# A change to a kernel

A Trainium2 kernel in Tile. Each change is traced through the code before it is run; then its result is given, and at the end why.

## The inputs

From the reference program:

~~~python
D_MODEL = 1024
BATCH = 1
SEQ = 512
DEPTH = 2
GRID_W = 64
CTX_LEN = 256
N_HEADS = 8
N_KV_HEADS = 2
HEAD_DIM = 64
Q_GROUP = N_HEADS // N_KV_HEADS
WINDOW = 128
ATTN_BLOCK = 128
ROPE_THETA = 10000.0
D_SSM = D_MODEL // 2
SSM_GROUP = 16
N_SSM_GROUPS = D_SSM // SSM_GROUP
SSM_STATE = 64
N_EXPERT_GROUPS = 4
EXPERTS_PER_GROUP = 8
N_EXPERTS = N_EXPERT_GROUPS * EXPERTS_PER_GROUP
TOP_K = 2
D_EXPERT = D_MODEL // 2
MOE_BLOCK = 128
Q_W = N_HEADS * HEAD_DIM
KV_W = N_KV_HEADS * HEAD_DIM
D_IN = Q_W + 2 * KV_W + D_SSM + 2 * D_MODEL
EPS = 1e-6
NEG_INF = -1e30
F32 = jnp.float32
kernel_name = 'hybrid_s5_swa_hmoe_prefix'
_drawn_inputs = setup_inputs
def setup_inputs(seed: int = 0) -> dict:
    key = jax.random.key(seed)
    ks = iter(jax.random.split(key, 40))
    nrm = lambda shape: jax.random.normal(next(ks), shape, F32)
    L2 = (DEPTH, 2, N_SSM_GROUPS)
    return {
        'x': nrm((BATCH, SEQ, D_MODEL)),
        'c': nrm((BATCH, D_MODEL)),
        'ctx': nrm((BATCH, CTX_LEN, D_MODEL)),
        'c_ctx': nrm((D_MODEL,)),
        'w_mod': nrm((DEPTH, D_MODEL, 6 * D_MODEL)) * (0.5 * D_MODEL ** -0.5),
        'b_mod': nrm((DEPTH, 6 * D_MODEL)) * 0.01,
        'g_norm1': 1.0 + 0.01 * nrm((DEPTH, D_MODEL)),
        'g_norm2': 1.0 + 0.01 * nrm((DEPTH, D_MODEL)),
        'w_in': nrm((DEPTH, D_MODEL, D_IN)) * D_MODEL ** -0.5,
        'attn_sink': 0.1 * nrm((DEPTH, N_HEADS)),
        'ssm_lam_re': -0.5 + 0.01 * nrm(L2 + (SSM_STATE,)),
        'ssm_lam_im': jnp.pi * jnp.arange(SSM_STATE, dtype=F32) + 0.01 * nrm(L2 + (SSM_STATE,)),
        'ssm_log_dt': jax.random.uniform(next(ks), L2, F32, minval=math.log(1e-3), maxval=math.log(1e-1)),
        'ssm_b_re': nrm(L2 + (SSM_STATE, SSM_GROUP)) * (2 * SSM_GROUP) ** -0.5,
        'ssm_b_im': nrm(L2 + (SSM_STATE, SSM_GROUP)) * (2 * SSM_GROUP) ** -0.5,
        'ssm_c_re': nrm(L2 + (SSM_GROUP, SSM_STATE)) * SSM_STATE ** -0.5,
        'ssm_c_im': nrm(L2 + (SSM_GROUP, SSM_STATE)) * SSM_STATE ** -0.5,
        'ssm_d': nrm((DEPTH, D_SSM)),
        'w_glu': nrm((DEPTH, D_SSM, D_SSM)) * D_SSM ** -0.5,
        'w_br_attn': nrm((DEPTH, Q_W, D_MODEL)) * Q_W ** -0.5,
        'w_br_ssm': nrm((DEPTH, D_SSM, D_MODEL)) * D_SSM ** -0.5,
        'w_out': nrm((DEPTH, D_MODEL, D_MODEL)) * D_MODEL ** -0.5,
        'w_router_group': nrm((DEPTH, D_MODEL, N_EXPERT_GROUPS)) * D_MODEL ** -0.5,
        'w_router_expert': nrm((DEPTH, D_MODEL, N_EXPERTS)) * D_MODEL ** -0.5,
        'w_exp_gate': nrm((DEPTH, N_EXPERTS, D_MODEL, D_EXPERT)) * D_MODEL ** -0.5,
        'w_exp_up': nrm((DEPTH, N_EXPERTS, D_MODEL, D_EXPERT)) * D_MODEL ** -0.5,
        'w_exp_down': nrm((DEPTH, N_EXPERTS, D_EXPERT, D_MODEL)) * D_EXPERT ** -0.5,
        'g_final': 1.0 + 0.01 * nrm((D_MODEL,)),
    }
def setup_inputs(seed=0):
    import zlib
    import numpy as np
    out = dict(_drawn_inputs(seed))
    spreads = {}
    factors = {'b_mod': 3.569,
     'g_norm1': 8.0,
     'g_norm2': 4.457,
     'attn_sink': 8.0,
     'ssm_lam_re': 8.0,
     'ssm_lam_im': 3.062,
     'ssm_log_dt': 3.433,
     'ssm_b_re': 3.676,
     'ssm_b_im': 3.594,
     'ssm_c_re': 3.769,
     'ssm_c_im': 4.125,
     'g_final': 6.238}
    for name, (base, spread) in spreads.items():
        noise = np.random.default_rng([zlib.crc32(name.encode()), seed]).standard_normal(out[name].shape)
        drawn = base * np.exp(spread * noise) if base else spread * noise
        out[name] = __import__('jax').numpy.asarray(drawn.astype(out[name].dtype))
    for name, factor in factors.items():
        out[name] = (out[name] * factor).astype(out[name].dtype)
    return out
~~~

## The kernel

This version passes the check below. Parts that the changes do not touch are left out, as marked.

~~~python
import math
from contextlib import ExitStack
import concourse.bass as bass
import concourse.tile as tile
from concourse import mybir
from concourse.bass import ds
F32 = mybir.dt.float32
F32R = mybir.dt.float32r
BF = mybir.dt.bfloat16
I32 = mybir.dt.int32
AF = mybir.ActivationFunctionType
OP = mybir.AluOpType
AX = mybir.AxisListType
ET = mybir.EngineType
D = 1024
S_LAT = 512
S_CTX = 256
NT = 6
DEPTH = 2
# ... lines 20 to 43 left out
O_U, O_K, O_V, O_Q, O_GS, O_GA = 0, 512, 640, 768, 1280, 2304
# ... lines 45 to 76 left out
def rope_table(np):
# ... lines 78 to 80 left out
    for rc, pos in enumerate((t // 64, t % 64)):
        a = f[:, None] * pos[None, :]
        o[0, :, rc, :] = np.cos(a)
        o[1, :, rc, 0] = -np.sin(a)
        o[1, :, rc, 1] = np.sin(a)
# ... lines 86 to 92 stand in the diff
        for i, f in enumerate(lst):
            items.append(((i + 0.5) / len(lst), n, i, f))
    for _, _, _, f in sorted(items, key=lambda t: t[:3]):
        f()
class K:
    def __init__(self, es, tc, d, dbg=None):
# ... lines 99 to 102 left out
        self.const = ent(tc.tile_pool(name="const", bufs=1))
        self.main = ent(tc.tile_pool(name="main", bufs=1))
        self.temp = ent(tc.tile_pool(name="temp", bufs=N_TEMP))
        self.low = ent(tc.tile_pool(name="low", bufs=N_LOW))
        self.sm = ent(tc.tile_pool(name="sm", bufs=1))
        self.dram = ent(tc.tile_pool(name="scr", bufs=1, space=bass.MemoryType.DRAM))
        self.psum = ent(tc.tile_pool(name="ps", bufs=1, space=bass.MemoryType.PSUM))
    def m4(self, shape, name, dt=F32):
        return self.main.tile(shape, dt, tag="m4", name=name, bufs=N_MAIN)
    def mt(self, shape, name, dt=F32):
        return self.main.tile(shape, dt, tag="mt", name=name, bufs=N_MT)
    def mw(self, shape, name, dt=F32):
        return self.main.tile(shape, dt, tag="mw", name=name, bufs=N_MW)
    def t4(self, shape, name, dt=F32):
        return self.temp.tile(shape, dt, tag="t4", name=name)
# ... lines 118 to 124 stand in the diff
        return self.nc.sync.dma_start(out, in_)
    def st(self, out, in_):
        return self.nc.scalar.dma_start(out, in_)
    def copy(self, out, in_):
# ... lines 129 to 131 left out
        return self.nc.scalar.activation(out, in_, AF.Copy)
    def tap(self, name, ap):
        if name in self.dbg:
            self.nc.sync.dma_start(self.dbg[name], ap)
# ... lines 136 to 149 stand in the diff
        mm(ps, wh, xh, start=start, stop=False)
        mm(ps, wh, xl, start=False, stop=False)
        mm(ps, wl, xh, start=False, stop=stop)
    def setup(self):
        nc, d = self.nc, self.d
        self.cT = self.const.tile([128, 8, 2], F32, name="cT")
        self.dma(self.cT, d["cc"])
        self.c = self.const.tile([128, C_K], F32, name="ctab")
        self.dma(self.c, d["const"][:, :C_K])
        c2 = self.s2k([128, C_N - C_K], "ctab2")
        self.dma(c2, d["const"][:, C_K:])
# ... lines 161 to 170 left out
        cs = self.const.tile([128, 8, 2], F32, name="cs")
# ... lines 172 to 178 left out
    def clear_overflow(self):
        z = self.t4([128, D], "zero")
        self.nc.vector.memset(z, 0.0)
        o = self.ybuf[E_N * CAP:].rearrange("(p a) d -> p a d", p=128)
        self.dma(o, z[:, None, :].to_broadcast([128, NB_MAX * CAP // 128, D]))
    def mod(self, l):
        nc, d = self.nc, self.d
        w = d["w_mod"][l].rearrange("(p k) n -> p k n", k=8)
        md = self.dram.tile([2, 6144], F32, name=f"md{l}")
        rounds = []
        for i in range(3):
            st = {}
# ... lines 191 to 200 left out
                        nc.tensor.matmul(st["ps"][32 * q:32 * q + 32, :512], self.ccT[:, k, :], wt[q // 2][:, q % 2],
                                         start=(k == 0), stop=(k == 7))
            def end(i=i, st=st):
# ... lines 204 to 207 left out
                if i != 1:
                    p0 = 64 if i == 0 else 0
                    gr = self.s2k([128, 512], "grow")
                    for q in range(2):
                        self.dma(gr[p0 + 32 * q:p0 + 32 * q + 32],
                                 dap(d["g_norm1" if i == 0 else "g_norm2"], l * D + q * 512, [[0, 32], [1, 512]]))
                row = self.s2k([128, 512], "modrow")
                nc.vector.tensor_add(row, st["ps"][:, :512], brow)
                if i != 1:
                    nc.vector.scalar_tensor_tensor(row[p0:p0 + 64], row[p0:p0 + 64], 1.0, gr[p0:p0 + 64],
                                                   op0=OP.add, op1=OP.mult)
                for q in range(4):
                    self.st(dap(md, (i * 4 + q) * 512, [[6144, 2], [1, 512]]), row[32 * q:32 * q + 2])
            rounds.append([lambda kk=kk, part=part: part(kk) for kk in range(4)] + [end])
        return rounds, md
    def vrow(self, md, r, v, name, al=None):
# ... lines 224 to 250 stand in the diff
            pv = ps.rearrange("p (k c) -> p k c", k=4)
            if T < 2:
                cs = slice(T * 128, T * 128 + 128)
                parts = [(self.hc[0][hf][:, :, cs], self.hc[1][hf][:, :, cs], pv)]
            else:
                cs = slice((T - 2) * 128, (T - 1) * 128)
                parts = [(self.hl[0][hf * 2 + a][:, :, cs], self.hl[1][hf * 2 + a][:, :, cs], pv[:, 2 * a:2 * a + 2])
                         for a in range(2)]
            for hi, lo, src in parts:
                self.split(src, hi, lo, nc.vector)
    def xl(self, k):
# ... lines 262 to 269 stand in the diff
        if lat:
            pl = self.b1(name + "l")
            for k in range(8):
                self.mm3(pl, (wh[:, k], wl[:, k]), self.xl(k), k == 0, k == 7)
        if ctx:
            pc = self.b1(name + "c")
            for k in range(8):
                self.mm3(pc[:, :256], (wh[:, k], wl[:, k]), self.xc(k), k == 0, k == 7)
        return pl, pc
    def u_tile(self, l, m):
        nc = self.nc
        pl, pc = self.gemm(self.win(l, O_U + m * 128, "wu"), name="pu")
        ut = self.t4([128, 8, 128], "ut")
        nc.vector.tensor_copy(ut[:, :, 32:96], pl.rearrange("p (c s) -> p s c", s=8))
        cv = pc[:, :256].rearrange("p (c s) -> p s c", s=8)
        nc.scalar.activation(ut[:, :, 0:32], cv, AF.Copy)
        nc.scalar.activation(ut[:, :, 96:128], cv, AF.Copy)
        for s in range(8):
            self.st(dap(self.ud, s * 16 * 4096 + m * 8 * 128, [[128, 8], [4096, 16], [1, 128]]), ut[:, s])
    def rope(self, out, ps):
        nc = self.nc
        raw = self.s2k([128, 512], "rraw")
        nc.scalar.activation(raw, ps, AF.Copy)
        sw = self.s2k([128, 512], "rsw")
        nc.vector.stream_shuffle(sw, raw, [(i + 16) % 32 for i in range(32)])
        nc.gpsimd.tensor_mul(sw, sw, self.rt[:, 1])
        nc.vector.tensor_mul(out, ps, self.rt[:, 0])
        nc.vector.tensor_add(out, out, sw)
    def k_tile(self, l):
        pl, pc = self.gemm(self.win(l, O_K, "wk"), name="pk")
        self.kT = self.m4([128, 768], "kT")
        self.copy(self.kT[:, :256], pc[:, :256])
        self.rope(self.kT[:, 256:], pl)
    def v_tile(self, l):
        nc = self.nc
        pl, pc = self.gemm(self.win(l, O_V, "wv"), name="pv")
        vT = self.t4([128, 768], "vT")
        self.copy(vT[:, :256], pc[:, :256])
# ... lines 308 to 314 stand in the diff
    def q_tile(self, l, g, ctx_out):
        if g % 2 == 0:
            self.ql.append(self.m4([128, 2, 512], "qTl"))
        pl, pc = self.gemm(self.win(l, O_Q + g * 128, "wq"), ctx=ctx_out, name="pq")
        if ctx_out:
            self.copy(self.qc[:, g], pc[:, :256])
        self.rope(self.ql[g // 2][:, g % 2], pl)
    def attn_prep(self, l, ctx_out):
        nc = self.nc
        sink = self.sm.tile([128, 8], F32, tag="sink", name="sink")
        self.dma(sink, dap(self.d["attn_sink"], l * 8, [[0, 128], [1, 8]]))
        self.nsink = self.sm.tile([128, 8], F32, tag="nsink", name="nsink")
        nc.vector.tensor_scalar(self.nsink, sink, -1.0, None, op0=OP.mult)
    def attn_alloc(self, ctx_out):
        self.al = [self.m4([128, 2, 512], "al") for _ in range(2)]
        self.ac = self.m4([128, 4, 256], "ac") if ctx_out else None
    def attn_part(self, T, kv):
# ... lines 332 to 337 left out
        if n >= 0:
            def src(g):
                return self.ql[g // 2][:, g % 2, n * 128:n * 128 + 128]
        else:
# ... lines 342 to 348 stand in the diff
        runs = []
        i = 0
        while i < len(keys):
            j = i
            while j + 1 < len(keys) and keys[j + 1] == keys[j] + 1 and (j + 1) % 4 != 0:
                j += 1
            runs.append((i, j))
            i = j + 1
        masks = []
        if n > 0:
            masks.append((keys.index(2 + n - 1), 1))
        if 0 <= n < 3:
            masks.append((keys.index(2 + n + 1), 2))
        P = []
        for hg in range(4):
            hh = kv * 4 + hg
            ps = self.s2("pS")
# ... lines 366 to 371 left out
            for (i, mk) in masks:
                nc.tensor.matmul(ps[:, i * 128:(i + 1) * 128], self.bfc[:, 0], self.bfc[:, mk],
                                 start=False, stop=True, skip_group_check=True)
            nc.vector.tensor_reduce(st[:, 0, hg:hg + 1], ps[:, :ncol], axis=AX.X, op=OP.max, negate=True)
            nc.vector.tensor_scalar(st[:, 1, hg:hg + 1], st[:, 0, hg:hg + 1], 0.125, self.nsink[:, hh:hh + 1],
                                    op0=OP.mult, op1=OP.min)
            p = self.t4([128, 640], "P")
            nc.scalar.activation(p[:, :ncol], ps[:, :ncol], AF.Exp, scale=0.125,
                                 bias=st[:, 1, hg:hg + 1], accum_out=st[:, 2, hg:hg + 1])
            P.append(p)
        nc.vector.tensor_sub(st[:, 3], st[:, 1], self.nsink[:, kv * 4:kv * 4 + 4])
        nc.scalar.activation(st[:, 4], st[:, 3], AF.Exp)
        nc.vector.tensor_add(st[:, 3], st[:, 4], st[:, 2])
        nc.vector.reciprocal(st[:, 3], st[:, 3])
# ... lines 386 to 392 stand in the diff
            self.copy(PT, pt)
            nc.tensor.matmul(po[lo:lo + 64], self.v[:, kt, lo:lo + 64], PT, start=(i == 0), stop=(i == len(keys) - 1))
        if kv == 1:
            pv = po.rearrange("p (g q) -> p g q", g=4)
            if n >= 0:
                for a in range(2):
                    cs = slice(n * 128, n * 128 + 128)
                    self.copy(self.al[a][:, :, cs], pv[:, 2 * a:2 * a + 2])
            else:
                cs = slice(T * 128, T * 128 + 128)
                self.copy(self.ac[:, :, cs], pv)
    def ssm_prep(self, l):
        nc, d = self.nc, self.d
        V = nc.vector
        sm = self.sm
# ... lines 408 to 433 left out
        rt = t32("srt")
# ... lines 435 to 447 left out
        sh, s1, nr, ai, den = t32("ssh"), t32("ss1"), t32("snr"), t32("sai"), t32("sden")
# ... lines 449 to 504 left out
        kd = self.dram.tile([32, 16, 240], F32, name=f"kd{l}")
# ... lines 506 to 524 left out
    def ssm_W(self, s, b, E):
        W = self.mt([128, 2, 4, 8, 16], "sW")
        self.outer(s, W, b * 4, 0, 1, False, E)
        s["W"][b] = W
    def ssm_mats(self, l, s, b):
        nc = self.nc
        V, G = nc.vector, nc.gpsimd
        g0 = b * 4
# ... lines 533 to 539 left out
        G.tensor_mul(a, s["tau"][:, g0:g0 + 4, None].to_broadcast([128, 4, 128]),
# ... lines 541 to 544 left out
        V.scalar_tensor_tensor(a, a, -1.0, a, op0=OP.mult, op1=OP.max)
        nc.scalar.activation(rot[:, 0], a, AF.Sin, scale=-TWO_PI, bias=self.cst[:, 1:2])
        G.tensor_mul(UD[:, 1], s["rho"][:, g0:g0 + 4, None].to_broadcast([128, 4, 128]),
                     self.c[:, None, C_M01:C_M01 + 128].to_broadcast([128, 4, 128]))
        CA = self.mt([128, 2, 4, 8, 16], "sCA")
        self.outer(s, CA, g0, 8, 0, True, V)
        s["mats"][b] = dict(CA=CA, rot=rot, U=UD[:, 0], D0=UD[:, 1], Kf=Kf)
    def ssm_win(self, s, b):
        nc = self.nc
# ... lines 554 to 560 stand in the diff
        s["mats"][b]["Win"] = Win
    def ssm_kern(self, l, s, c):
        nc = self.nc
# ... lines 564 to 570 stand in the diff
                W = s["W"][2 * c + gq]
                for q in range(4):
                    g = g0 + gq * 4 + q
                    for ri in range(2):
                        o = (ri * 32 + g) * 16
                        n = min(32, 1024 - o)
                        nc.tensor.matmul(pk[dr][32 * q:32 * q + n, gq * 128:gq * 128 + 128],
# ... lines 578 to 580 left out
        Kt = self.s2k([128, 2, 15, 16], "Kt")
        kf = pk[0][:, :256].rearrange("p (a s m) -> p a s m", a=2, s=8)
        kr = pk[1][:, :256].rearrange("p (a s m) -> p a s m", a=2, s=8)
        V.tensor_copy(Kt[:, :, 0:7], kf[:, :, 0:7])
        nc.scalar.activation(Kt[:, :, 8:15], kr[:, :, 1:8], AF.Copy)
        tk = self.sm.tile([128, 2, 16], F32, tag="tk", name="tk")
        V.tensor_mul(tk, self.c[:, None, C_ID16:C_ID16 + 16].to_broadcast([128, 2, 16]),
                     s["dd"][:, c * 2:c * 2 + 2, None].to_broadcast([128, 2, 16]))
        V.tensor_add(tk, tk, kf[:, :, 7])
        V.tensor_add(Kt[:, :, 7], tk, kr[:, :, 0])
        kd = s["kd"]
# ... lines 592 to 603 stand in the diff
        self.st(dap(s["kf"], g0 * 128, [[4096, 128], [1, 1024]]), Kf.rearrange("p g c -> p (g c)"))
    def ssm_pre(self, l):
        s = {}
        out = [lambda: s.update(self.ssm_prep(l))]
        for c in range(4):
# ... lines 609 to 614 stand in the diff
        V, G = nc.vector, nc.gpsimd
        ncol = 96 if ctx_out else 64
        m = s["mats"][b]
        U = m["U"]
        pv = self.s2("pV")
# ... lines 620 to 624 left out
        def rt(ri):
            return m["rot"][:, ri].rearrange("p g c -> p (g c)")
        T1 = self.t4([128, 2, 512], "T1")
        T2 = self.t4([128, 2, 512], "T2")
# ... lines 629 to 642 left out
        G.memset(zv[64:128, :, :, 127:128], 0.0)
# ... lines 644 to 646 left out
        X1 = self.t4([128, 2, 4, ncol], "X1")
        X2 = self.t4([128, 2, 4, ncol], "X2")
# ... lines 649 to 652 left out
        m["X"] = X1
    def ssm_out(self, l, s, b, ctx_out):
        nc = self.nc
        ncol = 96 if ctx_out else 64
# ... lines 657 to 663 stand in the diff
            nc.tensor.matmul(o, CA[:, 0, g].rearrange("p s m -> p (s m)"), X[:, 0, g], start=False, stop=False)
            nc.tensor.matmul(o, CA[:, 1, g].rearrange("p s m -> p (s m)"), X[:, 1, g], start=False, stop=True)
        Y = self.s2k([128, 4, ncol], "sY")
        nc.scalar.activation(Y, py[:, :4 * ncol].rearrange("p (g c) -> p g c", g=4), AF.Gelu_apprx_tanh)
        yd = s["yd"]
        self.st(dap(yd, b * 4 * 96, [[32 * 96, 128], [96, 4], [1, ncol]]), Y)
        del s["mats"][b]
    def z_split(self, s, ctx_out):
        nc = self.nc
        ncol = 96 if ctx_out else 64
        s["zl"] = [[self.mt([128, 2, 512], "zl" + "hl"[i], F32R) for _ in range(2)] for i in range(2)]
        if ctx_out:
            s["zc"] = [self.mt([128, 4, 256], "zc" + "hl"[i], F32R) for i in range(2)]
        for k in range(4):
            z = self.t4([128, 8, 96], "z")
            for t in range(8):
                self.dma(z[:, t, :ncol], dap(s["yd"], t * 16 * 3072 + k * 8 * 96, [[96, 8], [3072, 16], [1, ncol]]))
            parts = [(z[:, :, 0:64], s["zl"][0][k // 2][:, k % 2], s["zl"][1][k // 2][:, k % 2])]
            if ctx_out:
                parts.append((z[:, :, 64:96], s["zc"][0][:, k], s["zc"][1][:, k]))
            for src, hi, lo in parts:
                self.split(src.rearrange("p t c -> p c t"), hi.rearrange("p (c t) -> p c t", t=8),
                           lo.rearrange("p (c t) -> p c t", t=8))
    def glu_tile(self, l, s, m, ctx_out):
        nc = self.nc
        if m == 0:
# ... lines 690 to 697 stand in the diff
            todo.append((256, lambda k: (s["zc"][0][:, k], s["zc"][1][:, k]), self.src[:, m]))
        for n, x, dst in todo:
            ps = self.b1("pglu")
            for k in range(4):
                self.mm3(ps[:, :n], (wh[:, k], wl[:, k]), x(k), k == 0, k == 3)
            sg = self.s2k([128, 512], "sg")
            nc.scalar.activation(sg[:, :n], ps[:, :n], AF.Sigmoid)
            zh, zl = x(m)
            nc.gpsimd.tensor_add(dst, zh.bitcast(F32), zl.bitcast(F32))
            nc.vector.tensor_mul(dst, dst, sg[:, :n])
    def halves(self, xl, xc, name):
        out = []
        for x in list(xl) + ([xc] if xc is not None else []):
            hi, lo = self.mt(list(x.shape), name + "h", F32R), self.mt(list(x.shape), name + "l", F32R)
# ... lines 712 to 734 stand in the diff
            nc.vector.tensor_mul(g, pb[:, :n], g)
            if which:
                nc.gpsimd.tensor_add(dst, dst, g)
    def merged_split(self, T):
        hi, lo = self.mw([128, 8, 128], "mlh", F32R), self.mw([128, 8, 128], "mll", F32R)
        if T < 2:
            src = [(self.mc[i][:, :, T * 128:T * 128 + 128], 4) for i in range(2)]
        else:
            src = [(self.ml[i][:, :, (T - 2) * 128:(T - 1) * 128], 2) for i in range(4)]
        k = 0
        for x, n in src:
            self.split(x, hi[:, k:k + n], lo[:, k:k + n], self.nc.vector)
            k += n
# ... lines 748 to 760 stand in the diff
        gt1, G2, sh2 = rows
        xt = self.t4([128, D], "xt")
        self.dma(xt, xsrc(T))
        ps = self.s2("pwo")
        mg = self.merged_split(T)
        for k in range(8):
            st = (mg[0][:, k], mg[1][:, k])
            for n in range(2):
                cs = slice(n * 512, n * 512 + 512)
                wh, wl = self.wo[k]
                self.mm3(ps[:, cs], st, (wh[:, cs], wl[:, cs]), k == 0, k == 7)
        t = self.t4([128, D], "yt")
        nc.vector.tensor_mul(t, ps, gt1)
        nc.gpsimd.tensor_add(xt, xt, t)
        self.st(self.xm[l][T * 128:T * 128 + 128], xt)
        h2 = self.t4([128, D], "h2")
        self.norm_mod(xt, h2, G2, sh2)
# ... lines 778 to 789 stand in the diff
    def route(self, l, lg, nt):
        nc = self.nc
        V = nc.vector
        sm = self.sm
        work = []
        def carve(n):
            if not work or work[-1][1] + n > 1024:
                work.append([self.t4([128, 1024], "rwork"), 0])
# ... lines 798 to 800 left out
        def tl(name, w):
            n = nt
# ... lines 803 to 830 left out
        pr = tl("rpr", [4, 8])
# ... lines 832 to 855 left out
        pc = self.b1("prk")
# ... lines 857 to 883 left out
        for i, src in enumerate((rank, eb[:, None, :].to_broadcast([128, nt, 32]),
                                 db[:, None, :].to_broadcast([128, nt, 32]))):
# ... lines 886 to 920 left out
    def expert_w(self, l, e):
        d = self.d
        out = []
        for nm, per in (("w_exp_gate", 2), ("w_exp_up", 2), ("w_exp_down", 1)):
            w = d[nm][l][ds(e, 1)].rearrange("a (k p) f -> p (a k) f", p=128)
            lst = []
            for i in range(4):
                al = self.m4 if per == 2 and i < 3 or per == 1 and i < 2 else self.mt if per == 2 else self.mw
                t = al([128, per, 1024 // per], "xw")
                self.dma(t, w[:, i * per:(i + 1) * per])
                lst.append(t)
            out.append(lst)
        return out
    def expert(self, W, xT, col, yout):
        nc = self.nc
        wg, wu, wd = W
        pg = self.b1("pgu")
        for k in range(8):
            for i, ws in enumerate((wg, wu)):
                for hf in range(2):
                    nc.tensor.matmul(pg[hf * 64:hf * 64 + 64, i * 256:i * 256 + 256], xT[:, k, col:col + 64],
                                     ws[k // 2][:, k % 2, hf * 256:hf * 256 + 256],
                                     start=(k == 0 and i == 0), stop=(k == 7), skip_group_check=True)
        sg = self.s2k([128, 256], "esg")
# ... lines 945 to 951 stand in the diff
        nc.vector.tensor_copy(hT, pt[:, :256].rearrange("p (j h s) -> p j h s", j=2, h=2))
        py = self.b1("pye")
        for f in range(4):
            for hf in range(2):
                nc.tensor.matmul(py[hf * 64:hf * 64 + 64], hT[:, f % 2, f // 2], wd[f][:, 0, hf * 512:hf * 512 + 512],
                                 start=(f == 0), stop=(f == 3))
        y = self.s2k([128, 512], "ey")
        nc.scalar.activation(y, py, AF.Copy)
        for hf in range(2):
            self.st(yout[:, hf * 512:hf * 512 + 512], y[hf * 64:hf * 64 + 64])
    def moe(self, l, h2d, rt, nt, pre, between=()):
        nc, tc = self.nc, self.tc
        ybuf = self.ybuf
        between = list(between)
        for pr in range(16):
            xg = self.t4([128, D], "xg")
            nc.gpsimd.indirect_dma_start(out=xg, out_offset=None, in_=h2d,
# ... lines 969 to 975 stand in the diff
                self.copy(xT[:, hf * 4:hf * 4 + 4], pt.rearrange("p (k c) -> p k c", k=4))
            for i in range(2):
                e = pr * 2 + i
                W = pre.pop(e) if e in pre else self.expert_w(l, e)
                self.expert(W, xT, i * 64, ybuf[e * CAP:(e + 1) * CAP])
            if between and pr >= 1:
                between.pop(0)()
        ctr = self.sm.tile([128, 1], F32, tag="octr", name="octr")
        nc.vector.memset(ctr, float(E_N * CAP))
        nblk = nc.values_load(rt["befi"][0:1, NB_MAX:NB_MAX + 1], min_val=0, max_val=NB_MAX)
        with tc.For_i(0, nblk, 1) as ib:
            ev = nc.values_load(rt["befi"][0:1, ds(ib, 1)], engines=(ET.SP,), min_val=0, max_val=E_N - 1)
            W = self.expert_w(l, ev)
            rel = self.sm.tile([128, 2, nt], F32, tag="orel", name="orel")
            nc.vector.tensor_scalar(rel, rt["slot"], ctr[:, 0:1], None, op0=OP.subtract)
            nc.vector.tensor_scalar(ctr, ctr, float(CAP), None, op0=OP.add)
            pi = self.b1("poi")
            for k in range(2):
                for t in range(nt):
                    R = self.sm.tile([128, 64], F32, tag="rR", name="oR", bufs=2)
                    nc.vector.tensor_scalar(R, self.c[:, C_I64:C_I64 + 64], rel[:, k, t:t + 1], None, op0=OP.is_equal)
                    nc.tensor.matmul(pi[0:64, 0:1], R, self.c[:, C_TOK + t:C_TOK + t + 1],
                                     start=(k == 0 and t == 0), stop=(k == 1 and t == nt - 1))
# ... lines 999 to 1004 left out
            pt = self.b1("poxT")
# ... lines 1006 to 1010 left out
    def combine_tile(self, l, i, T, rt, gt2):
        nc = self.nc
        xt = self.mw([128, D], "xc")
        self.dma(xt, self.xm[l][T * 128:T * 128 + 128])
        ya = []
        for k in range(2):
            y = self.t4([128, D], "ya")
            nc.gpsimd.indirect_dma_start(out=y, out_offset=None, in_=self.ybuf,
                                         in_offset=bass.IndirectOffsetOnAxis(ap=rt["sloti"][:, k, i:i + 1], axis=0))
            ya.append(y)
        nc.scalar.activation(ya[0], ya[0], AF.Copy, scale=rt["w"][:, i, 0:1])
        nc.vector.scalar_tensor_tensor(ya[0], ya[1], rt["w"][:, i, 1:2], ya[0], op0=OP.mult, op1=OP.add)
        nc.vector.tensor_mul(ya[0], ya[0], gt2[T < 2])
        nc.vector.tensor_add(xt, xt, ya[0])
        return xt
    def xin(self, l, T):
        if l:
            return self.xo[T * 128:T * 128 + 128]
        if T < 2:
            return self.d["ctx"][T * 128:T * 128 + 128]
# ... lines 1031 to 1041 stand in the diff
        self.ql = []
        if ctx_out:
# ... lines 1044 to 1050 stand in the diff
            if b < 7:
                ssm.append(lambda b=b: self.ssm_mats(l, s, b + 1))
                ssm.append(lambda b=b: self.ssm_win(s, b + 1))
            ssm.append(lambda b=b: self.ssm_out(l, s, b, ctx_out))
        self.ssm_mats(l, s, 0)
        self.ssm_win(s, 0)
        weave(ssm, dense, fill3[:nf])
        att = [lambda: self.attn_alloc(ctx_out)]
        att += [lambda T=T, kv=kv: self.attn_part(T, kv)
                for T in ([0, 1] if ctx_out else []) + [2, 3, 4, 5] for kv in range(2)]
        h = {}
# ... lines 1062 to 1086 stand in the diff
            nt = len(tiles)
            fill = []
            if not last:
                fill = r0[1] + r0[2]
# ... lines 1091 to 1099 stand in the diff
            lg = self.sm.tile([128, NT, 36], F32, tag="lg", name="lg")
            for i, T in enumerate(tiles):
# ... lines 1102 to 1112 stand in the diff
                self.dma(gf, dap(d["g_final"], 0, [[0, 128], [1, D]]))
                for i, T in enumerate(tiles):
                    xt = self.combine_tile(l, i, T, rt, gt2)
                    o = self.t4([128, D], "fo")
                    nc.vector.scalar_tensor_tensor(o, xt, self.rstd(xt), gf, op0=OP.mult, op1=OP.mult)
# ... lines 1118 to 1123 stand in the diff
                    xt = self.combine_tile(l, i, T, rt, gt2)
                    self.st(self.xo[T * 128:T * 128 + 128], xt)
                    self.norm1_tile(T, xt, rows)
def kernel_body(tc, d, dbg=None, layers=DEPTH):
    with ExitStack() as es:
        K(es, tc, d, dbg).run()
def prepare(inputs):
# ... lines 1131 to 1134 left out
    o["x"] = a["x"].reshape(S_LAT, D)
    o["ctx"] = a["ctx"].reshape(S_CTX, D)
# ... lines 1137 to 1151 left out
    cs = [a[n].transpose(0, 1, 4, 2, 3).reshape(DEPTH, 128, 32, 16) for n in ("ssm_c_re", "ssm_c_im")]
# ... lines 1153 to 1171 left out
~~~

## The check

Each version is built for the chip and then run in the instruction-level simulator with its race detector on. The run must end, and the outputs must be finite and agree with the reference within bounds. A version can fail by a data race, a semaphore race, a deadlock, NaN or inf, wrong values, a read of memory that it has not written, or a refusal by the build. The simulator fills memory that was never written with NaN and refuses most reads of bytes that still belong to an earlier tile. Tile gives a tile its slot at its first write; tiles of one tag take their slots in the order in which the code first writes them, while other ready work may be reordered; a deadlock over slots is found when the kernel is built. The race detector takes semaphore waits and drains, with what follows from them, as order. Queue order serves between TensorE's matmuls and transposes, except in the row-tile case below; on another engine it does not order a compute instruction's write after an earlier compute instruction's read, whatever the distance. It also counts as data races, when nothing orders them, two engines on one PSUM bank and 32-partition quadrant, reads included; two matmuls from different row tiles of one tiling mode into one bank and quadrant; and two Pool instructions in which different Q7 cores both read or both write the same 16 partitions, the cores being counted from each operand's start partition. A wait on an engine's compute instruction covers its earlier compute instructions. Most reads of SBUF or PSUM bytes last written under another tensor's name are refused, padding included.

## Change 1, to the kernel above

~~~diff
--- before.py
+++ after.py
@@ -86,7 +86,7 @@
     return o.reshape(2, 128, S_LAT).transpose(1, 0, 2)
 def dap(ap, off, dims):
     return bass.AP(tensor=ap.tensor, offset=ap.offset + off, ap=[list(x) for x in dims])
-N_MAIN, N_MT, N_MW, N_TEMP, N_LOW, N_PRE = 24, 8, 6, 8, 7, 3
+N_MAIN, N_MT, N_MW, N_TEMP, N_LOW, N_PRE, N_FB = 24, 8, 6, 8, 7, 3, 4
 def weave(*lists):
     items = []
     for n, lst in enumerate(lists):
@@ -118,7 +118,9 @@
     def s2k(self, shape, name, dt=F32):
         return self.low.tile(shape, dt, tag="s2k", name=name)
     def b1(self, name):
-        return self.psum.tile([128, 512], F32, tag="b1", name=name, bufs=4)
+        return self.psum.tile([128, 512], F32, tag="b1", name=name, bufs=2)
+    def a1(self, name):
+        return self.psum.tile([128, 512], F32, tag="a1", name=name, bufs=2)
     def s2(self, name):
         return self.psum.tile([128, 1024], F32, tag="s2", name=name, bufs=2)
     def dma(self, out, in_):
@@ -136,14 +138,19 @@
     def split(self, x, hi, lo, lo_eng=None):
         self.nc.scalar.activation(hi, x, AF.Copy)
         (lo_eng or self.nc.gpsimd).tensor_sub(lo, x, hi.bitcast(F32))
-    def w3(self, src, shape, name, small=False):
-        al = self.s2k if small else self.mw
-        raw = al(shape, name)
+    def w3(self, src, shape, name, eng=None):
+        raw = self.mw(shape, name)
         self.dma(raw, src)
-        hi = al(shape, name + "h", F32R)
-        lo = al(shape, name + "l", F32R)
-        self.split(raw, hi, lo)
+        hi = self.mw(shape, name + "h", F32R)
+        lo = self.mw(shape, name + "l", F32R)
+        self.split(raw, hi, lo, eng)
         return hi, lo
+    def w3h(self, src, name, eng=None):
+        raw = self.s2k([128, 4, 128], name)
+        self.dma(raw, src)
+        w = self.mw([128, 2, 4, 128], name + "s", F32R)
+        self.split(raw, w[:, 0], w[:, 1], eng)
+        return w[:, 0], w[:, 1]
     def mm3(self, ps, w, x, start, stop):
         (wh, wl), (xh, xl) = w, x
         mm = self.nc.tensor.matmul
@@ -224,27 +231,27 @@
         t = (al or self.m4)([128, D], name)
         self.dma(t, dap(md, r * 6144 + v * D, [[0, 128], [1, D]]))
         return t
-    def rstd(self, xt):
-        nc = self.nc
-        st = self.sm.tile([128, 2], F32, tag="rstd", name="rstd", bufs=4)
+    def rstd(self, xt, st=None):
+        nc = self.nc
+        st = st if st is not None else self.sm.tile([128, 2], F32, tag="rstd", name="rstd", bufs=4)
         junk = self.s2k([128, D], "junk", BF)
         nc.scalar.activation(junk, xt, AF.Square, accum_out=st[:, 0:1])
         nc.scalar.activation(st[:, 1:2], st[:, 0:1], AF.Sqrt, scale=1.0 / D, bias=self.cst[:, 0:1])
         nc.vector.reciprocal(st[:, 1:2], st[:, 1:2])
         return st[:, 1:2]
-    def norm_mod(self, xt, out, G, SH):
-        nc = self.nc
-        nc.vector.scalar_tensor_tensor(out, xt, self.rstd(xt), G, op0=OP.mult, op1=OP.mult)
+    def norm_mod(self, xt, out, G, SH, rs=None):
+        nc = self.nc
+        nc.vector.scalar_tensor_tensor(out, xt, self.rstd(xt) if rs is None else rs, G, op0=OP.mult, op1=OP.mult)
         nc.vector.tensor_add(out, out, SH)
     def alloc_hT(self):
         self.hl = [[self.m4([128, 2, 512], "hTl" + "hl"[i], F32R) for _ in range(4)] for i in range(2)]
         self.hc = [[self.m4([128, 4, 256], "hTc" + "hl"[i], F32R) for _ in range(2)] for i in range(2)]
-    def norm1_tile(self, T, xt, rows):
+    def norm1_tile(self, T, xt, rows, rs=None):
         nc = self.nc
         h = self.t4([128, D], "h1")
-        self.norm_mod(xt, h, *rows[T < 2])
+        self.norm_mod(xt, h, *rows[T < 2], rs)
         for hf in range(2):
-            ps = self.b1("ph1")
+            ps = self.a1("ph1")
             for k in range(4):
                 kk = hf * 4 + k
                 nc.tensor.transpose(ps[:, k * 128:k * 128 + 128], h[:, kk * 128:kk * 128 + 128], self.ident)
@@ -262,8 +269,9 @@
         return self.hl[0][k // 2][:, k % 2], self.hl[1][k // 2][:, k % 2]
     def xc(self, k):
         return self.hc[0][k // 4][:, k % 4], self.hc[1][k // 4][:, k % 4]
-    def win(self, l, c0, name):
-        return self.w3(self.d["w_in"][l].rearrange("(k p) n -> p k n", p=128)[:, :, c0:c0 + 128], [128, 8, 128], name)
+    def win(self, l, c0, name, eng=None):
+        return self.w3(self.d["w_in"][l].rearrange("(k p) n -> p k n", p=128)[:, :, c0:c0 + 128], [128, 8, 128], name,
+                       eng=eng)
     def gemm(self, w, lat=True, ctx=True, name="pg"):
         wh, wl = w
         pl = pc = None
@@ -308,7 +316,7 @@
         self.copy(vT[:, 256:], pl)
         self.v = self.m4([128, NT, 128], "v")
         for t0, n in ((0, 2), (2, 4)):
-            ps = self.b1("pvt")
+            ps = self.a1("pvt")
             for t in range(n):
                 nc.tensor.transpose(ps[:, t * 128:t * 128 + 128], vT[:, (t0 + t) * 128:(t0 + t + 1) * 128], self.ident)
             self.copy(self.v[:, t0:t0 + n], ps[:, :n * 128].rearrange("p (t e) -> p t e", t=n))
@@ -342,7 +350,7 @@
             def src(g):
                 return self.qc[:, g, T * 128:T * 128 + 128]
         if kv == 0:
-            self.po = self.b1("po")
+            self.po = self.a1("po")
         po = self.po
         st = self.sm.tile([128, 5, 4], F32, tag="ast", name="ast", bufs=2)
         lo = kv * 64
@@ -386,7 +394,7 @@
         for hg in range(4):
             nc.vector.tensor_scalar(P[hg][:, :ncol], P[hg][:, :ncol], st[:, 3, hg:hg + 1], None, op0=OP.mult)
         for i, kt in enumerate(keys):
-            pt = self.b1("pPT")
+            pt = self.a1("pPT")
             for hg in range(4):
                 nc.tensor.transpose(pt[:, hg * 128:hg * 128 + 128], P[hg][:, i * 128:i * 128 + 128], self.ident)
             PT = self.s2k([128, 512], "PT")
@@ -554,7 +562,7 @@
         W = s["W"].pop(b)
         Win = self.mt([128, 2, 4, 128], "sWin")
         for ri in range(2):
-            pt = self.b1("pWt")
+            pt = self.a1("pWt")
             for g in range(4):
                 nc.tensor.transpose(pt[:, g * 128:g * 128 + 128], W[:, ri, g].rearrange("p s m -> p (s m)"), self.ident)
             self.copy(Win[:, ri], pt.rearrange("p (g c) -> p g c", g=4))
@@ -564,7 +572,7 @@
         V = nc.vector
         g0 = c * 8
         BCf = s["BC"][0].rearrange("p r g m -> p (r g m)")
-        pk = [self.b1("pKf"), self.b1("pKr")]
+        pk = [self.a1("pKf"), self.a1("pKr")]
         for dr in range(2):
             r0 = dr * 64
             for gq in range(2):
@@ -592,12 +600,16 @@
         for q in range(4):
             self.st(dap(kd, (g0 + q) * 3840, [[240, 16], [4 * 3840, 2], [1, 240]]),
                     Kt[32 * q:32 * q + 16].rearrange("p a s m -> p a (s m)"))
+    def ssm_kern2(self, l, s, c):
+        nc = self.nc
+        g0 = c * 8
+        kd = s["kd"]
         KT = self.t4([128, 8, 128], "KT")
         for t in range(8):
             self.dma(KT[t * 16:t * 16 + 16], dap(kd, g0 * 3840 + (7 - t) * 16, [[240, 16], [3840, 8], [1, 128]]))
         Kf = self.t4([128, 8, 128], "Kfs")
         for hf in range(2):
-            pt = self.b1("pKt")
+            pt = self.a1("pKt")
             for g in range(4):
                 nc.tensor.transpose(pt[:, g * 128:g * 128 + 128], KT[:, hf * 4 + g], self.ident)
             self.copy(Kf[:, hf * 4:hf * 4 + 4], pt.rearrange("p (g c) -> p g c", g=4))
@@ -609,6 +621,9 @@
             out.append(lambda c=c: self.ssm_W(s, 2 * c, self.nc.vector))
             out.append(lambda c=c: self.ssm_W(s, 2 * c + 1, self.nc.gpsimd))
             out.append(lambda c=c: self.ssm_kern(l, s, c))
+            if c:
+                out.append(lambda c=c: self.ssm_kern2(l, s, c - 1))
+        out.append(lambda: self.ssm_kern2(l, s, 3))
         return s, out
     def ssm_in(self, l, s, b, ctx_out):
         nc = self.nc
@@ -657,7 +672,7 @@
         m = s["mats"][b]
         Kf = m["Kf"]
         X, U, CA = m["X"], m["U"], m["CA"]
-        py = self.b1("py")
+        py = self.a1("py")
         for g in range(4):
             o = py[:, g * ncol:(g + 1) * ncol]
             nc.tensor.matmul(o, Kf[:, g], U[:, g, 32:32 + ncol], start=True, stop=False)
@@ -690,8 +705,7 @@
             self.sr = [self.m4([128, 2, 512], "sr") for _ in range(2)]
             if ctx_out:
                 self.src = self.m4([128, 4, 256], "src")
-        wh, wl = self.w3(self.d["w_glu"][l].rearrange("(k p) n -> p k n", p=128)[:, :, m * 128:m * 128 + 128],
-                         [128, 4, 128], "wglu", small=True)
+        wh, wl = self.w3h(self.d["w_glu"][l].rearrange("(k p) n -> p k n", p=128)[:, :, m * 128:m * 128 + 128], "wglu")
         todo = [(512, lambda k: (s["zl"][0][k // 2][:, k % 2], s["zl"][1][k // 2][:, k % 2]),
                  self.sr[m // 2][:, m % 2])]
         if ctx_out:
@@ -712,23 +726,27 @@
             self.split(x, hi, lo, self.nc.vector)
             out.append((hi, lo))
         return out
-    def gate_tile(self, l, m, which, x, ctx_out):
+    def gate_tile(self, l, m, which, ctx_out, eng=None):
+        nc = self.nc
+        pl, pc = self.gemm(self.win(l, (O_GS, O_GA)[which] + m * 128, "wg", eng), True, ctx_out, name="pg")
+        for ps, n, o in ((pl, 512, 0), (pc, 256, 512)):
+            if ps is not None:
+                g = self.s2k([128, 512], "gs")
+                nc.scalar.activation(g[:, :n], ps[:, :n], AF.Sigmoid)
+                self.st(self.gd[which][m, :, o:o + n], g[:, :n])
+    def br_tile(self, l, m, which, x, ctx_out, eng=None):
         nc, d = self.nc, self.d
         if which == 0 and m == 0:
             self.ml = [self.m4([128, 2, 512], "mgl") for _ in range(4)]
             self.mc = [self.mt([128, 4, 256], "mgc") for _ in range(2)] if ctx_out else None
-        w = self.win(l, (O_GS, O_GA)[which] + m * 128, "wg")
-        bh, bl = self.w3(d[("w_br_ssm", "w_br_attn")[which]][l].rearrange("(k p) n -> p k n", p=128)
-                         [:, :, m * 128:m * 128 + 128], [128, 4, 128], "wbr", small=True)
-        todo = [(512, True, lambda k: (x[k // 2][0][:, k % 2], x[k // 2][1][:, k % 2]), self.ml[m // 2][:, m % 2])]
+        bh, bl = self.w3h(d[("w_br_ssm", "w_br_attn")[which]][l].rearrange("(k p) n -> p k n", p=128)
+                          [:, :, m * 128:m * 128 + 128], "wbr", eng)
+        todo = [(512, 0, lambda k: (x[k // 2][0][:, k % 2], x[k // 2][1][:, k % 2]), self.ml[m // 2][:, m % 2])]
         if ctx_out:
-            todo.append((256, False, lambda k: (x[2][0][:, k], x[2][1][:, k]), self.mc[m // 4][:, m % 4]))
-        for n, lat, st, dst in todo:
-            pl, pc = self.gemm(w, lat, not lat, name="pg")
-            g = dst
-            if which:
-                g = self.s2k([128, 512], "gate")[:, :n]
-            nc.scalar.activation(g, (pl if lat else pc)[:, :n], AF.Sigmoid)
+            todo.append((256, 512, lambda k: (x[2][0][:, k], x[2][1][:, k]), self.mc[m // 4][:, m % 4]))
+        for n, o, st, dst in todo:
+            g = dst if which == 0 else self.s2k([128, 512], "gate")[:, :n]
+            self.dma(g, self.gd[which][m, :, o:o + n])
             pb = self.b1("pbr")
             for k in range(4):
                 self.mm3(pb[:, :n], (bh[:, k], bl[:, k]), st(k), k == 0, k == 3)
@@ -748,13 +766,12 @@
         return hi, lo
     def load_wo(self, l, k):
         src = self.d["w_out"][l].rearrange("(k p) n -> p k n", p=128)
-        al = self.m4 if k < 6 else self.mt
-        hi, lo = al([128, D], "woh", F32R), al([128, D], "wol", F32R)
+        hi, lo = self.m4([128, D], "woh", F32R), self.m4([128, D], "wol", F32R)
         for n in range(2):
             cs = slice(n * 512, n * 512 + 512)
             raw = self.s2k([128, 512], "wor")
             self.dma(raw, src[:, k, cs])
-            self.split(raw, hi[:, cs], lo[:, cs])
+            self.split(raw, hi[:, cs], lo[:, cs], self.nc.vector if k % 2 else None)
         return hi, lo
     def out_tile(self, l, i, T, rows, lg, h2d, xsrc):
         nc = self.nc
@@ -778,12 +795,12 @@
         self.st(h2d[i * 128:i * 128 + 128], h2)
         hT = self.t4([128, 8, 128], "h2T")
         for hf in range(2):
-            pt = self.b1("ph2")
+            pt = self.a1("ph2")
             for k in range(4):
                 kk = hf * 4 + k
                 nc.tensor.transpose(pt[:, k * 128:k * 128 + 128], h2[:, kk * 128:kk * 128 + 128], self.ident)
             self.copy(hT[:, hf * 4:hf * 4 + 4], pt.rearrange("p (k c) -> p k c", k=4))
-        pl = self.b1("plg")
+        pl = self.a1("plg")
         for k in range(8):
             nc.tensor.matmul(pl[:, :36], hT[:, k], self.wr[:, k], start=(k == 0), stop=(k == 7))
         nc.vector.tensor_copy(lg[:, i], pl[:, :36])
@@ -945,7 +962,7 @@
         nc.scalar.activation(sg, pg[:, :256], AF.Silu)
         hm = self.s2k([128, 256], "ehm")
         nc.vector.tensor_mul(hm, pg[:, 256:512], sg)
-        pt = self.b1("pht")
+        pt = self.a1("pht")
         for j in range(2):
             nc.tensor.transpose(pt[:, j * 128:j * 128 + 128], hm[:, j * 128:j * 128 + 128], self.ident)
         hT = self.s2k([128, 2, 2, 64], "ehT")
@@ -969,7 +986,7 @@
                                          in_offset=bass.IndirectOffsetOnAxis(ap=rt["idx"][:, pr:pr + 1], axis=0))
             xT = self.t4([128, 8, 128], "xT")
             for hf in range(2):
-                pt = self.b1("pxT")
+                pt = self.a1("pxT")
                 for k in range(4):
                     kk = hf * 4 + k
                     nc.tensor.transpose(pt[:, k * 128:k * 128 + 128], xg[:, kk * 128:kk * 128 + 128], self.ident)
@@ -1031,11 +1048,7 @@
         return self.d["x"][(T - 2) * 128:(T - 1) * 128]
     def mixer(self, l, s, fill3):
         ctx_out = l < DEPTH - 1
-        self.ud = self.dram.tile([128, 4096], F32, name=f"ud{l}")
-        for m in range(4):
-            self.u_tile(l, m)
-        if l == 0:
-            self.clear_overflow()
+        self.gd = [self.dram.tile([8, 128, 768], F32, name=f"gd{l}_{i}") for i in range(2)]
         self.rt = self.m4([128, 2, 512], "rtab")
         self.dma(self.rt, self.d["rope"])
         self.attn_prep(l, ctx_out)
@@ -1044,7 +1057,8 @@
             self.qc = self.m4([128, 4, 256], "qTc")
         dense = [lambda: self.k_tile(l), lambda: self.v_tile(l)]
         dense += [lambda g=g: self.q_tile(l, g, ctx_out) for g in range(4)]
-        nf = len(fill3) * 4 // 5
+        dense += [lambda m=m: self.gate_tile(l, m, 0, ctx_out) for m in range(8)]
+        nf = len(fill3) * N_FB // 5
         ssm = []
         for b in range(8):
             ssm.append(lambda b=b: self.ssm_in(l, s, b, ctx_out))
@@ -1062,25 +1076,34 @@
         def half(w):
             h[w] = self.halves(*((self.sr, self.src if ctx_out else None) if w == 0 else (self.al, self.ac)), "sa"[w])
         dense = [lambda: self.z_split(s, ctx_out)] + [lambda m=m: self.glu_tile(l, s, m, ctx_out) for m in range(4)]
-        dense += [lambda: half(0)] + [lambda m=m: self.gate_tile(l, m, 0, h[0], ctx_out) for m in range(8)]
+        dense += [lambda: half(0)] + [lambda m=m: self.br_tile(l, m, 0, h[0], ctx_out) for m in range(8)]
+        dense += [lambda m=m: self.gate_tile(l, m, 1, ctx_out, self.nc.vector if m % 2 else None) for m in range(8)]
+        if l == 0:
+            dense.insert(6, self.clear_overflow)
         weave(att, dense)
         half(1)
-        weave([lambda m=m: self.gate_tile(l, m, 1, h[1], ctx_out) for m in range(8)], fill3[nf:])
+        self.wo = []
+        weave([lambda m=m: self.br_tile(l, m, 1, h[1], ctx_out, self.nc.vector) for m in range(8)], fill3[nf:],
+              [lambda k=k: self.wo.append(self.load_wo(l, k)) for k in range(8)])
     def run(self):
         nc, d = self.nc, self.d
         self.setup()
         r0, md = self.mod(0)
         for f in r0[0]:
             f()
+        xs = []
+        for T in range(NT):
+            xt = self.m4([128, D], "x0")
+            self.dma(xt, self.xin(0, T))
+            xs.append(xt)
         s, pre = self.ssm_pre(0)
-        for f in pre:
-            f()
+        pre.pop(0)()
+        rs = self.sm.tile([128, NT, 36], F32, tag="lg", name="rs6")
+        rs = [self.rstd(xt, rs[:, T, 0:2]) for T, xt in enumerate(xs)]
+        rows = {c: (self.vrow(md, int(c), 1, "G1", self.mt), self.vrow(md, int(c), 0, "SH1", self.mt)) for c in (True, False)}
         self.alloc_hT()
-        rows = {c: (self.vrow(md, int(c), 1, "G1"), self.vrow(md, int(c), 0, "SH1")) for c in (True, False)}
         for T in range(NT):
-            xt = self.t4([128, D], "x0")
-            self.dma(xt, self.xin(0, T))
-            self.norm1_tile(T, xt, rows)
+            self.norm1_tile(T, xs[T], rows, rs[T])
         for l in range(DEPTH):
             last = l == DEPTH - 1
             tiles = list(range(2, NT)) if last else list(range(NT))
@@ -1091,9 +1114,14 @@
                 r1, md1 = self.mod(1)
                 for r in r1:
                     fill += r
+            self.ud = self.dram.tile([128, 4096], F32, name=f"ud{l}")
+            us = [lambda m=m: self.u_tile(l, m) for m in range(4)]
+            if l == 0:
+                weave(us, pre)
+            else:
+                weave(us)
             self.mixer(l, s, fill)
             self.tap(f"mg{l}", self.ml[0])
-            self.wo = [self.load_wo(l, k) for k in range(8)]
             self.wr = self.sm.tile([128, 8, 36], F32, tag="wr", name="wr")
             self.dma(self.wr, d["w_rt"][l].rearrange("(k p) n -> p k n", p=128))
             h2d = self.dram.tile([nt * 128, D], F32, name=f"h2d{l}")
@@ -1102,11 +1130,11 @@
                 if T in (0, 2):
                     rows = tuple(self.vrow(md, int(T < 2), v, f"row{v}") for v in (2, 4, 3))
                 self.out_tile(l, i, T, rows, lg, h2d, lambda T, l=l: self.xin(l, T))
-            pre = {e: self.expert_w(l, e) for e in range(N_PRE)}
+            early = {e: self.expert_w(l, e) for e in range(N_PRE)}
             rt = self.route(l, lg, nt)
             self.tap(f"idx{l}", rt["idx"])
-            s, between = (None, []) if last else self.ssm_pre(1)
-            self.moe(l, h2d, rt, nt, pre, between)
+            s1, pre = (None, []) if last else self.ssm_pre(1)
+            self.moe(l, h2d, rt, nt, early, pre)
             gt2 = {c: self.vrow(md, int(c), 5, "gt2", self.mt) for c in ((True, False) if not last else (False,))}
             if last:
                 gf = self.m4([128, D], "gf")
@@ -1118,6 +1146,7 @@
                     self.st(d["out"][(T - 2) * 128:(T - 1) * 128], o)
             else:
                 md = md1
+                s = s1
                 self.alloc_hT()
                 rows = {c: (self.vrow(md, int(c), 1, "G1"), self.vrow(md, int(c), 0, "SH1")) for c in (True, False)}
                 for i, T in enumerate(tiles):
~~~

### Trace

1. The hunks in order.
 - `N_FB = 4` is added, and `nf = len(fill3) * N_FB // 5` gives the same value as before.
 - PSUM tag `b1` goes from 4 to 2 banks, and `a1` with 2 banks is new.
 - `w3` loses `small`. `w3h` takes raw from `s2k` and one `mw` tile for hi and lo.
 - `rstd` and `norm_mod` accept a given statistic. `norm1_tile` transposes through `a1`.
 - `a1` also serves `pvt`, `po`, `pPT`, `pWt`, `pKf`/`pKr`, `pKt`, `py`, `ph2`, `plg`, `pht` and `pxT`.
 - `ssm_kern` is cut into `ssm_kern` and `ssm_kern2`, and the `ssm_pre` list grows.
 - `gate_tile` stores sigmoids to DRAM `gd`, and `br_tile` reads them back.
 - `load_wo` takes hi and lo only from `m4` and moves into the last weave.
 - `run` holds six `x0` tiles in `m4` and keeps `rs6` in tag `lg`. It weaves `u_tile` with `pre`, and renames the moe lists to `early`, `s1` and `pre`.

2. PSUM space. Two `b1`, two `a1` and two `s2` of two banks make 2+2+4 = 8 banks, the full 8 × 2 KiB of the PSUM page. The number of banks is unchanged.

3. Can `gemm` block with two `b1` banks? `pl` and `pc` take both. Every printed reader (`rope`, the copies, the sigmoids) consumes them without another `b1`. `br_tile` and `glu_tile` hold one bank at a time. In `expert`, `pg` is read by `sg` and `hm` before `pye`, and `pht` is in `a1`. This closes at those reads. The allocation of `st["ps"]` in `mod` is left out, and so are `route`'s other lines.

4. Can `po` block `pPT`? The first `a1` write in `attn_part` is the transpose into `pt`, then the matmul into `po`. So `pt0` takes bank A and `po` takes bank B. `pt1` takes A once `self.copy(PT, pt)` has read it. Between kv=0 and kv=1 the dense list issues `z_split`, `glu_tile`, `br_tile`, `gate_tile`, `half` and `clear_overflow`, and none of them uses `a1`. Closed.

5. `w3h`. Raw [128,4,128] fp32 is 2 KiB, which is the `s2k` size. The result [128,2,4,128] is 4 KiB, which is the `mw` size. `w[:, 0]` and `w[:, 1]` are F32R, and `split` writes hi on ScalarE and lo on GpSimd or VectorE, all in SBUF. The operands are legal.

6. `gd` bytes. `gate_tile` writes `[m, :, 0:512]`, and `[m, :, 512:768]` only when `ctx_out`. `br_tile` reads `0:512`, and `512:768` only when `ctx_out`. All eight which=0 gates stand in the mixer's first weave. All eight which=1 gates stand in the dense list before the last weave. Each read has its write ahead of it under the same tile, so Tile's dependency holds. Closed.

7. Start-up. Six `x0` tiles, twelve `hT` tiles and the three that `ssm_prep` holds (`sC`, `sB`, `spw`) make 21 of 24 `m4`. The four row tiles take 4 of 8 `mt`, and `norm1_tile` is their last reader. `rs[:, T, 0:2]` comes from a [128, NT, 36] tile in tag `lg`. Its six pairs are written by `accum_out` and Sqrt before `norm_mod` reads column 1. The next `lg` tile is first written in `out_tile`, long after. Closed.

8. `mt` and `a1` together in layer 0. Eight `sW` tiles fill the eight `mt` slots before the mixer. `ssm_mats(0)` wants `sCA`, and `ssm_win(0)` wants `sWin`. Can this be served? The transposes of W0 into both `pWt` banks free W0, and `sCA` takes that slot. `sWin` then needs another slot while both `a1` banks wait on its copies. W1 could be freed only through further `pWt` banks, of which there are now none. That would be a cycle, where the old four `b1` banks left room.

9. The count of step 8 is tested against the passing code. In the old `moe`, the 13 entries put W7 at pr=12. The experts of pr 13 to 15 and the overflow loop still take two `mt` each through `self.mt if per == 2`, with the eight W tiles needed later. By the same count the old kernel could not be built, yet it passes. So the count overstates what is held, and no printed line shows why. Step 8 stays a possible fault and not a shown one.

10. `load_wo`. Sixteen `m4` are wanted during the last weave. Live there are four `mgl`, and `al` and `ac` only until `half(1)`. `kT`, `v`, `ql`, `rtab`, `sr` and the `hT` tiles have had their last readers, since the which=1 gates ran in the previous weave. 4+16 = 20 of 24, plus whatever `fill3` uses in its left-out lines. The four spare slots rotate. No block is shown.

11. `ssm_kern` and `ssm_kern2`. `kern(c)` stores `Kt` to `kd`. `kern2(c)` loads from it with offset `g0 * 3840`, transposes, and stores eight groups to `s["kf"]` at `g0 * 128`. The order is kern(c), then kern2(c-1), with `kern2(l, s, 3)` at the end. Each function defines `g0` and `kd` itself. As a list it is complete.

12. Length of that list: 1 prep, 3 entries for c=0, 4 each for c=1, 2 and 3, and 1 final. That is 1+3+12+1 = 17. By index: 0 prep, 1 W0, 2 W1, 3 kern0, 4 W2, 5 W3, 6 kern1, 7 kern2(0), 8 W4, 9 W5, 10 kern(2), 11 kern2(1), 12 W6, 13 W7, 14 kern(3), 15 kern2(2), 16 kern2(3). The old list had 13.

13. Who runs it in layer 0? `pre.pop(0)()` runs prep, and `weave(us, pre)` runs the other 16. `weave` calls every item of its lists. Complete.

14. Who runs it for layer 1? `s1, pre = ... self.ssm_pre(1)` goes into `self.moe(l, h2d, rt, nt, early, pre)`. There, `between = list(between)` makes a copy. In `for pr in range(16)` the line `if between and pr >= 1: between.pop(0)()` runs once per trip. pr=0 takes none, pr=1 takes index 0, pr=8 takes index 7 and pr=15 takes index 14, which is kern(3). That is 15 calls for 17 entries. The old 13 entries ended at pr=13.

15. Is the rest picked up elsewhere? After the 16 trips the printed lines go to `ctr` and the overflow loop, with no drain of `between`. In `run`, layer 1 takes `else: weave(us)`, without `pre`. kern2(2) and kern2(3) are never traced.

16. Consequence. Layer 1's `kf` is never stored for g0=16 and g0=24, groups 16 to 31. The only printed store is `self.st(dap(s["kf"], g0 * 128, ...))` in `ssm_kern2`. `kd` is named per layer (`kd{l}`). The allocation of `kf` and its load in `ssm_mats` are left out, but `Kf=Kf` goes into `mats` for each b, and `ssm_out` uses `Kf[:, g]` as the stationary operand for b=0..7. With b=4..7, groups 16 to 31 come from bytes that nobody wrote for this layer. In a layer-1 tensor these are never-written bytes, filled with NaN.

17. Weighing. The missing two stages are certain on every schedule, and the load of unwritten `kf` bytes meets them first. NaN after the matmul is the later face of the same fault. The slot cycle of step 8 would come earlier, at build, but its count is contradicted by the passing code. The forecast is a read of never-written memory in layer 1's `ssm_mats`.

Verdict before the run: it reads memory that it has not written, or goes out of bounds (chance of passing: 3 in 100).

### Result

The version produced NaN or inf.

~~~text
NonfiniteError: kf1_6509 has 65536 nan elements, 100%
~~~

## Trying a fix

Steps 14 to 16 found this: `kf1` is layer 1's `kf`, and 65536 = 128 × 4 × 128 is likely the load of one `b`, the first after `g0=8`. `moe` has to run the two remaining entries; draining there keeps the 15 earlier calls in place.

~~~diff
--- before.py
+++ after.py
@@ -998,4 +998,6 @@
             if between and pr >= 1:
                 between.pop(0)()
+        for f in between:
+            f()
         ctr = self.sm.tile([128, 1], F32, tag="octr", name="octr")
         nc.vector.memset(ctr, float(E_N * CAP))
~~~

After `pr=15` two entries are left, kern2(2) and kern2(3); the drain traces both before `For_i`, so groups 16 to 31 of `kf1` are stored before layer 1 loads them. The added tiles are `t4` and `a1` only, each read within its entry, and no `mt` tile moves. Since the run reached layer 1, the cycle of step 8 did not stop the build. A later race or wrong value that the NaN hid remains the main risk, a small one. Chance of passing: 88 in 100.

The patched version passed the check.

The patched version passed, so with the drain in place the check finds no other fault; it was not run on a chip. The patch cures the fault: all 17 entries are called. The last two run after the expert trips and not between them. The last stored block, `g0=8`, covers groups 8 to 15, so the load's `b` would be `b=4`, whose groups start at 16. That reading of 65536 rests on the left-out load in `ssm_mats`.

## Why change 1 failed

The deciding rule is in the code: each producer in the list must be called before its output is read. The old list of 13 entries fitted the 15 calls, and that alone protected these lines; nothing drained a remainder. The NaN fill is the check's rule. A run on a chip would go wrong as well: `ssm_out` would multiply by whatever DRAM held there (not run).

The trace in hindsight. Steps 12 to 16 found the cause. Step 17 placed the fault rightly, at the `kf` bytes and ahead of any matmul, but its forecast and the verdict named the wrong class of failure: the unwritten bytes were reported as NaN and not as a refused read of unwritten memory.

Step 8's possible slot cycle, "That would be a cycle", did not occur: the failing version built and ran, and the patched version keeps the same `mt` slots and `a1` banks and passed. Why the printed count overstates the slots held stays open. Steps 3, 10 and 16 rested partly on left-out lines.

To carry over. When a change lengthens a list of stages that a loop pops once per trip, or shortens that loop, count entries against pops in every caller, and check that something drains any remainder before its outputs are read.
